# Network: pooling mixer, attention, convolution module, and feed-forward blocks

A Trainium2 kernel in raw Bass, and a series of changes to it. Each change is traced through the code, then its result is given.

The kernel holds the residual `res` in SBUF as eight feature tiles of 512 tokens and runs the layers in sequence, each phase built from weight units that the sync engine streams into the four slots of `raw`. After the pooling phase, the scalar engine copies each unit into a high part `whi`, the vector engine subtracts to get the low part `wlo`, and the tensor engine multiplies in three passes through `three`. In the `ain` phase, each of eight feature tiles gets a gated input in `hc`, and its 31 convolution taps are shared out: the tensor engine uses diagonal matrices, the scalar engine fills `tapped`, and the vector engine does its own and late taps before `collect` sums them into `hv`. Buffers that live only in one phase share the `overlay` region. Each engine has its own instruction stream, and counted semaphores such as `chain_done`, `acc_free`, `conv_done` and `hc_ready` order them.

## The inputs

The reference program's inputs, by name, type and shape:

~~~text
x: float32 [1, 512, 1024]
pool_w: float32 [1, 4, 256, 256]
pool_b: float32 [1, 4, 256]
pool_scale: float32 [1, 1024]
attn_w_qkv: float32 [1, 1024, 1536]
attn_b_qkv: float32 [1, 1536]
attn_sinks: float32 [1, 16]
attn_w_o: float32 [1, 1024, 1024]
norm_mix: float32 [2, 1024]
norm_ffn: float32 [2, 1024]
ffn_w_in: float32 [2, 1024, 5632]
ffn_conv_w: float32 [2, 3, 5632]
ffn_conv_b: float32 [2, 5632]
ffn_w_out: float32 [2, 2816, 1024]
norm_f: float32 [1024]
mix_norm_2: float32 [1, 1024]
mlp_norm_2: float32 [1, 1024]
mlp_w1_2: float32 [1, 1024, 4096]
mlp_w2_2: float32 [1, 4096, 1024]
a_w_in_2: float32 [1, 1024, 2048]
a_b_in_2: float32 [1, 2048]
a_conv_w_2: float32 [1, 31, 1024]
a_conv_b_2: float32 [1, 1024]
a_ln_g_2: float32 [1, 1024]
a_ln_b_2: float32 [1, 1024]
a_w_out_2: float32 [1, 1024, 1024]
a_b_out_2: float32 [1, 1024]
b_w_in_2: float32 [0, 1024, 3072]
b_conv_w_2: float32 [0, 3, 1024]
b_w_out_2: float32 [0, 1024, 1024]
c_w_qkv_2: float32 [0, 1024, 3072]
c_q_norm_2: float32 [0, 64]
c_k_norm_2: float32 [0, 64]
c_w_f_2: float32 [0, 1024, 16]
c_b_f_2: float32 [0, 16]
c_w_out_2: float32 [0, 1024, 1024]
d_w_in_2: float32 [0, 1024, 3072]
d_w_g1_2: float32 [0, 1024, 16]
d_w_g2_2: float32 [0, 16, 512]
d_b_g_2: float32 [0, 512]
d_o_norm_2: float32 [0, 256]
d_w_out_2: float32 [0, 1024, 1024]
~~~

## The kernel

This version passes the check below. Parts that the changes do not touch are left out, as marked.

~~~python
from contextlib import ExitStack
import numpy as np
import concourse.bass as bass
from concourse import mybir
F32 = mybir.dt.float32
F32R = mybir.dt.float32r
ALU = mybir.AluOpType
ACT = mybir.ActivationFunctionType
AX_X = mybir.AxisListType.X
P = 128
D = 1024
T = 512
C = D // P
NBLK = T // P
EPS = 1e-6
WINDOWS = (2, 4, 8, 16)
PAD = max(WINDOWS)
HEADS, KV, HD = 16, 4, 64
REP = HEADS // KV
FF_PAIRS = 2816 // P
FF_PARTS = (8, 8, 6)
MLP_PARTS = (8, 8, 8, 8)
TAPS = 31
PE_TAPS = (8, 7, 6, 6, 6, 6, 11, 12)
DIAGS = 3
POOL_TAPS = (11, 11, 11, 11, 11, 11, 10, 5)
LATE_TAPS = (4, 5, 6, 6, 6, 6, 1, 0)
PARTS = 6
SLOTS = 4
AHEAD = 3
KT = 8
MASKED = -1.0e30
OVERLAY = 17584
MIX_STEPS = 16
VEC_PARTS = [("pool_b", C), ("pool_scale", C), ("g_mix0", C), ("g_mix1", C), ("g_ffn0", C), ("g_ffn1", C),
             ("g_final", C), ("g_mix2", C), ("g_mlp2", C), ("b_qkv", 12), ("b_in", 2 * C), ("conv_b", C),
             ("ln_g", C), ("ln_b", C), ("b_out", C), ("sinks", HEADS), ("glu", 2 * FF_PAIRS * 8),
             ("conv_w", C * TAPS)]
VEC = {}
# ... lines 40 to 43 left out
VEC_COLS = _at
CST_DIST, CST_INV, CST_ID = 0, 2 * P, 2 * P + PAD
CST_COLS = CST_ID + P
SLOPE = [float(np.float32(2.0 ** (-8.0 / HEADS * (h + 1)))) for h in range(HEADS)]
QKV_ORDER = (8, 10, 0, 1, 2, 3, 9, 11, 4, 5, 6, 7)
FIRST_UNITS = 6
STEPS = [(pr, n, ih) for pr in range(2) for n in range(NBLK) for ih in range(2)]
QKV_SLOT_TILES, WO_SLOT_TILES = 7, 8
WO_SLOT = 7
WO_HALVES = [(kh, th, c) for kh in range(2) for th in range(2) for c in range(C)]
SPLIT_SLOT = {0: (9,), 1: (10,), 2: (11,), 4: (12,), 5: (13,), 6: (14,), 7: (15,), 12: (16,), 13: (17,), 14: (18,), 15: (19,)}
QKV_EVICT_SLOT = {1: 6, 3: 8}
QKV_EVICT_EARLY = {3: 7, 5: 9, 6: 10, 7: 11}
QKV_OUT_SLOT = {2: 6, 3: 7, 4: 8, 5: 9, 6: 10, 7: 11}
V1_SLOT = 4
HALF_SLOT = 16
class Phase:
    def __init__(self, name, weights, units, tiles, unit, chain):
        self.name, self.weights, self.units, self.tiles = name, weights, units, tiles
        self.unit, self.chain = unit, chain
        self.end_chain = chain + (2 * units if name == "pool" else units)
def plan(w):
    phases, unit, chain = {}, 0, 0
    def add(name, weights, units, tiles):
        nonlocal unit, chain
        phases[name] = ph = Phase(name, weights, units, tiles, unit, chain)
        unit, chain = unit + units, ph.end_chain
# ... lines 71 to 89 left out
def row(t, c):
    if isinstance(c, int):
        return t[:, c, :]
    return t[:, bass.ds(c, 1), :].rearrange("p o n -> p (o n)")
def col(t, e):
    return t[:, e:e + 1] if isinstance(e, int) else t[:, bass.ds(e, 1)]
# ... lines 96 to 106 left out
def build(nc, xT, vec_in, cst_in, w_in, out):
    ph, UNITS, CHAINS = plan(w_in)
    order = list(ph.values())
    with ExitStack() as ctx:
        def sb(name, shape, dt=F32, scope=ctx):
            return scope.enter_context(nc.sbuf_tensor(name, shape, dt))
        def sem(name):
            return ctx.enter_context(nc.semaphore(name))
# ... lines 115 to 133 left out
            qkvT = sb("qkvT", [P, 12, T], F32, own)
            olo = sb("olo", [P, C, T], F32R, own)
            vt = sb("vt", [P, NBLK, 2, P], F32, own)
            prob = sb("prob", [P, 3, REP, 2 * P], F32, own)
            pT = sb("pT", [P, 2, 2, REP * P], F32, own)
            stat = sb("stat", [P, 6, NBLK * KV, REP], F32, own)
        with ExitStack() as own:
            ylo = sb("ylo", [P, C, T], F32R, own)
            yhi = sb("yhi", [P, C, T], F32R, own)
        with ExitStack() as own:
            hv = sb("hv", [P, C, T], F32, own)
            hc = sb("hc", [P, 2, TAPS - 1 + T], F32, own)
            dg = sb("dg", [P, DIAGS, max(PE_TAPS) * P], F32, own)
            tapped = sb("tapped", [P, PARTS, T], F32, own)
        sb("overlay", [P, OVERLAY])
        res = sb("res", [P, C, T])
        raw = sb("raw", [P, SLOTS, KT * P])
        vec = sb("vec", [P, VEC_COLS])
        cst = sb("cst", [P, CST_COLS])
        ones = sb("ones", [P, P])
        eps = sb("eps", [P, 5])
        gfm = sb("gfm", [P, C])
        pbs = sb("pbs", [P, C])
        q_scale = sb("q_scale", [P, C])
        r1 = sb("r1", [P, T])
# ... lines 159 to 166 left out
        bank = [ctx.enter_context(nc.psum_tensor(f"bank{b}", [P, T], F32)) for b in range(8)]
# ... lines 168 to 211 left out
        max_steps = sem("max_steps")
        exp_done = sem("exp_done")
        den_steps = sem("den_steps")
        pT_done = sem("pT_done")
        pT_ready = sem("pT_ready")
        pv_done = sem("pv_done")
        p_scaled = sem("p_scaled")
        o_hi = sem("o_hi")
        o_lo = sem("o_lo")
        x2_ready = sem("x2_ready")
        sig_ready = sem("sig_ready")
        hc_ready = sem("hc_ready")
        diag_ready = sem("diag_ready")
        conv_done = sem("conv_done")
        tapped_ready = sem("tapped_ready")
        tapped_steps = sem("tapped_steps")
        tap_steps = sem("tap_steps")
        late_steps = sem("late_steps")
        hv_ready = sem("hv_ready")
        mean_done = sem("mean_done")
        xc_ready = sem("xc_ready")
        xcsq_ready = sem("xcsq_ready")
        early_pair = sem("early_pair")
        late_sums = sem("late_sums")
        sqsum_done = sem("sqsum_done")
# ... lines 237 to 242 left out
        def v(name, e=0):
            return col(vec, VEC[name] + e)
        qb, qs = pbs, q_scale
        dist = cst[:, CST_DIST:CST_DIST + 2 * P]
        def o_at(t, s):
            pr, n, ih = STEPS[s]
            return t[:, 4 * pr:4 * pr + 4, n * P:(n + 1) * P].rearrange("p (h i) q -> p h i q", h=2)[:, :, ih, :]
        def wo_unit_end(j):
            return WO_HALVES[j][1] == 1 and WO_HALVES[j][2] % 2 == 1
        def wo_ends(j):
            return sum(wo_unit_end(i) for i in range(j + 1))
        def wait_wo_evicted(eng, j):
            if wo_unit_end(j):
                eng.wait_ge(acc_free, ph["wo"].chain + wo_ends(j))
            else:
                eng.wait_ge(wo_free, j + 1 - wo_ends(j))
        def square_of(c):
            return sq[:, c] if c < 2 else tmp[:, c - 2] if c < 6 else gate[:, c - 6]
        on = slice(PAD, PAD + P + PAD)
        NORMS = ["pool", "ffn0", "qkv", "ffn1", "ain", "mlp"]
        GAIN = {"pool": "g_mix0", "ffn0": "g_ffn0", "qkv": "g_mix1", "ffn1": "g_ffn1", "mlp": "g_mlp2"}
        X = {"ffn0": 0, "qkv": C, "ffn1": 2 * C, "ain": 4 * C, "mlp": 5 * C}
        SS = {"ffn0": 1, "qkv": 10, "ffn1": 19, "ain": 36, "mlp": 36 + 17}
        SQ = {"ffn0": 0, "qkv": 8, "ffn1": 16, "ain": 32, "mlp": 48}
        ND = {"ffn0": 0, "qkv": 1, "ffn1": 2, "ain": 3, "mlp": 5}
        RR = {"pool": 0, "ffn0": 1, "qkv": 2, "ffn1": 3, "ain": 4, "mlp": 7}
        pair0, act0 = {}, {}
        pairs = acts = 0
        for name in ph:
            kind, _, part = name.rpartition("_up")
            if kind.startswith("ffn"):
                pair0[name], act0[name] = pairs, acts
# ... lines 275 to 278 left out
        def used(unit):
            return 2 * unit + 2 if isinstance(unit, int) and unit < 4 else unit + 5
        def loads(base, i, k):
            return 16 * (i + (base + k) // SLOTS + 1)
        block = ctx.enter_context(nc.Block())
        @block.sync
        def _(sp):
# ... lines 286 to 300 left out
            def load_qkv(p, e):
                sp.wait_ge(lo_done, p.unit + e - SLOTS + 1)
                sp.dma_start(raw[:, e % SLOTS, :], p.weights[QKV_ORDER[e]]).then_inc(w_loaded[e % SLOTS], 16)
            def load_wo(p, e):
                kh, c = e // SLOTS, 2 * (e % SLOTS)
                sp.wait_ge(lo_done, p.unit + e - SLOTS + 1)
                sp.dma_start(raw[:, e % SLOTS, :].rearrange("p (c n) -> p c n", c=2),
                             p.weights[c:c + 2, :, 4 * kh * P:4 * (kh + 1) * P].rearrange("c p n -> p c n"))\
                    .then_inc(w_loaded[e % SLOTS], 16)
# ... lines 310 to 316 left out
            for c in range(C):
                sp.wait_ge(acc_free, last.chain + c + 1)
                sp.dma_start(out[:, c, :], res[:, c, :]).then_inc(stored, 16)
            sp.wait_ge(stored, 16 * C)
# ... lines 321 to 370 left out
        def _(pe):
            def three(out_, hi, lo, mh, ml, first, last):
                nc.tensor.matmul(out_, hi, mh, start=first, stop=False)
                nc.tensor.matmul(out_, hi, ml, start=False, stop=False)
                return nc.tensor.matmul(out_, lo, mh, start=False, stop=last)
# ... lines 376 to 400 left out
            def sum_features(name, which=0):
                adds = 17 if name in ("ain", "ffn1") else 9
                pe.wait_ge(ssum_ready, SS[name] + adds)
                if which == 0:
                    pe.wait_ge(rms_ready, RR[name])
                nc.tensor.matmul(norm[which][:], ones[:], ssum[:, which, :], start=True, stop=True)\
                    .then_inc(norm_done, 1)
# ... lines 408 to 417 left out
            def down(name, buf, acts_before):
                p = ph[name]
                pe.wait_ge(act_lo, acts_before + p.tiles)
                run(pe, lambda i: [chain(p, i, k, ahi[:, buf], alo[:, buf]) for k in range(SLOTS)],
                    C // SLOTS)
            def feed_forward(kind, parts):
                for q in range(len(parts)):
                    project(f"{kind}_up{q}", kind if q == 0 else None)
                    if q:
                        down(f"{kind}_down{q - 1}", (q - 1) % 2, act0[f"{kind}_up{q - 1}"])
                q = len(parts) - 1
                down(f"{kind}_down{q}", q % 2, act0[f"{kind}_up{q}"])
# ... lines 430 to 480 left out
            def keys(n):
                return P if n == 0 else 0
# ... lines 483 to 529 left out
            def qkv_tile(x):
# ... lines 531 to 536 left out
                if t == C - 1:
                    mm.then_inc(chain_done, 1)
            def wo_tile(x):
                j, t = x // 4, x % 4
# ... lines 541 to 546 left out
                if t == 0:
                    pe.wait_ge(lo_done, unit + 1)
                    pe.wait_ge(o_lo, 8 * kh + 4 * th + 4)
                    if j < 2:
                        pe.wait_ge(acc_free, wo.chain - 1 + j)
                    elif last_pass and c in (2, 3):
                        pe.wait_ge(biased, REP * len(STEPS))
                    else:
                        wait_wo_evicted(pe, j - 4 if last_pass and c >= 4 else j - 2)
                mm = three(at[:, 0:2 * P], whi[:, k, w], wlo[:, k, w], ohi[:, 4 * kh + t, tok_],
                           olo[:, 4 * kh + t, tok_], t == 0, t == 3)
                if t == 3:
                    mm.then_inc(chain_done if wo_unit_end(j) else wo_done, 1)
            qkv_left, wo_left = iter(range(8 * (12 - FIRST_UNITS))), iter(range(4 * len(WO_HALVES)))
            def dense(s):
# ... lines 562 to 583 left out
                    value_transposes(1)
                if s >= 3:
                    values(s - 3)
                if s:
                    dense(s)
            for x in wo_left:
                wo_tile(x)
            wait_wo_evicted(pe, len(WO_HALVES) - 3)
            feed_forward("ffn1", FF_PARTS)
            p = ph["ain"]
            def convolve(c):
                b = c % 2
                pe.wait_ge(hc_ready, c + 2)
                pe.wait_ge(diag_ready, c + 1)
                if c >= 2:
                    pe.wait_ge(hv_ready, c - 1)
                for k in range(PE_TAPS[c]):
                    w = slice(k * P, (k + 1) * P)
                    mm = nc.tensor.matmul(bank[6 + b][:], dg[:, c % DIAGS, w], hc[:, b, k:k + T],
                                          start=(k == 0), stop=(k == PE_TAPS[c] - 1))
                mm.then_inc(conv_done, 1)
            def feature_sum(c):
                if c == 0:
                    pe.wait_ge(rms_ready, RR["ain"] + 2)
                pe.wait_ge(hv_ready, c + 1)
                mm = nc.tensor.matmul(norm[0][:], ones[:], hv[:, c, :], start=(c == 0), stop=(c == C - 1))
                if c == C - 1:
                    mm.then_inc(mean_done, 1)
            for c in range(C):
                if c == 0:
                    first_chains("ain", "ain")
                for k in (2 * (c % 2), 2 * (c % 2) + 1) if c else ():
# ... lines 616 to 628 left out
            pe.wait_ge(lo_done, p.unit + 2)
            pe.wait_ge(acc_free, p.chain - 2)
            for t in range(C):
                pe.wait_ge(ln_lo, t + 1)
                w = slice(t * P, (t + 1) * P)
                for k in range(2):
                    mm = three(acc[k][:], whi[:, k, w], wlo[:, k, w], yhi[:, t, :], ylo[:, t, :],
                               t == 0, t == C - 1)
                    if t == C - 1:
                        mm.then_inc(chain_done, 1)
            for k in range(2, p.units):
                chain(p, k // SLOTS, k % SLOTS, yhi, ylo)
            feed_forward("mlp", MLP_PARTS)
        @block.scalar
        def _(act):
            def split_hi(base, i, k, tiles=KT):
                if isinstance(i, int) and base + SLOTS * i + k >= UNITS:
                    return
                s, unit = k % SLOTS, base + SLOTS * i + k
                act.wait_ge(w_loaded[s], loads(base, i, k))
                if not (isinstance(unit, int) and unit < SLOTS):
                    act.wait_ge(chain_done, used(unit - SLOTS))
                nc.scalar.activation(whi[:, s, 0:tiles * P], raw[:, s, 0:tiles * P], ACT.Copy)\
                    .then_inc(hi_done, 1)
            def prepare(name, c, buf, reads_done):
# ... lines 654 to 659 left out
                if reads_done:
                    act.wait_ge(chain_done, reads_done)
                nc.scalar.activation(row(xh, c), row(res, c), ACT.Copy, scale=gain).then_inc(xh_ready, 1)
                if name == "ain":
# ... lines 664 to 668 left out
            def root(name, which=0):
                act.wait_ge(norm_done, ND[name] + 1)
                nc.scalar.activation(rms[:], norm[which][:], ACT.Sqrt, scale=1.0 / D, bias=eps[:, 0:1])\
                    .then_inc(rms_ready, 1)
            def finish(name, norm_name, reads_done):
                p = ph[name]
                def step(i):
                    for k in range(SLOTS):
                        split_hi(p.unit, i, k + AHEAD)
                        act.wait_ge(acc_free, p.chain + SLOTS * i + k + 1)
                        prepare(norm_name, SLOTS * i + k, k % 2, reads_done)
                run(act, step, C // SLOTS)
            def plain(name, peel_last=False):
                p = ph[name]
                run(act, lambda i: [split_hi(p.unit, i, k + AHEAD) for k in range(SLOTS)], p.units // SLOTS,
                    peel_last=peel_last)
# ... lines 685 to 721 left out
            def feed_forward(kind, parts, layer, next_norm):
                n = len(parts)
                for q in range(n):
                    up = f"{kind}_up{q}"
                    free = ph[f"{kind}_down{q - 2}"].end_chain if q >= 2 else ph[up].chain
                    if kind == "mlp":
                        mlp_up(up, q % 2, kind if q == 0 else None, free)
                    else:
                        ffn_up(up, layer, q % 2, kind if q == 0 else None, free)
                    if q:
                        plain(f"{kind}_down{q - 1}")
                if next_norm:
                    finish(f"{kind}_down{n - 1}", next_norm, ph[f"{kind}_up{n - 1}"].end_chain)
                else:
                    plain(f"{kind}_down{n - 1}", peel_last=True)
# ... lines 737 to 747 left out
            def square(c):
                if c % 2 == 0:
                    act.wait_ge(x_in[c // 2], 16)
                nc.scalar.activation(square_of(c), res[:, c, :], ACT.Square).then_inc(squared, 1)
            def weigh_pooled(g):
                act.wait_ge(w_loaded[g], 16)
                nc.scalar.activation(wg[:, g, 0, :].rearrange("p (o n) -> p o n", o=2),
                                     raw[:, g, 0:4 * P].rearrange("p (o t n) -> p o t n", o=2, t=2)[:, :, 0, :],
                                     ACT.Copy, scale=v("g_mix0", 2 * g)).then_inc(hi_done, 1)
            def bias_residual(c):
                act.wait_ge(chain_done, 2 * (c // 2) + 2)
                nc.scalar.activation(res[:, c, :], res[:, c, :], ACT.Identity, bias=col(pbs, c))\
                    .then_inc(res_biased, 1)
            def weigh_mixed(b):
                nc.scalar.activation(mixed[:, b], mix[:, 1 if b == 0 else 0], ACT.Copy, scale=rinv4[:, b:b + 1])\
                    .then_inc(mixed_act, 1)
# ... lines 764 to 799 left out
            def copy_v(pr):
                act.wait_ge(vT_done, pr + 1)
                nc.scalar.activation(vt[:, :, pr, :], bank[7][:].rearrange("p (n d) -> p n d", n=NBLK),
                                     ACT.Copy).then_inc(v_ready, 1)
# ... lines 804 to 811 left out
            def copy_pT(s):
# ... lines 813 to 816 left out
                for b in range(b0, 2):
                    last = nc.scalar.activation(pT[:, s % 2, b, :], bank[4 + b][:], ACT.Copy)
                last.then_inc(pT_ready, 1)
            def out_hi(s):
                act.wait_ge(pv_done, s + 1)
                nc.scalar.activation(o_at(ohi, s), bank[6][:, 0:2 * P].rearrange("p (j q) -> p j q", j=2), ACT.Copy)\
                    .then_inc(o_hi, 1)
            def prepare_half(m):
                th, c = divmod(m, C)
                at = slice(th * 2 * P, (th + 1) * 2 * P)
                wait_wo_evicted(act, len(WO_HALVES) - 2 * C + m)
                act.wait_ge(ssum_ready, SS["ffn1"] + m)
                act.wait_ge(chain_done, ph["qkv"].end_chain)
                nc.scalar.activation(xh[:, c, at], res[:, c, at], ACT.Copy, scale=v("g_ffn1", c)).then_inc(xh_ready, 1)
                nc.scalar.activation(sq[:, m % 2, at], res[:, c, at], ACT.Square).then_inc(sq_ready, 1)
            last = len(STEPS) - 1
# ... lines 833 to 850 left out
                for m in SPLIT_SLOT.get(s, ()):
                    split_hi(p.unit, 0, m)
                if s <= last:
                    exps(s)
                if s >= HALF_SLOT:
                    prepare_half(2 * (s - HALF_SLOT))
                    prepare_half(2 * (s - HALF_SLOT) + 1)
            for m in range(2 * (last + 4 - HALF_SLOT), 2 * C):
                if m in (C + 1, C + 3, C + 5):
                    split_hi(wo.unit, 0, C + (m - C) // 2)
                prepare_half(m)
            feed_forward("ffn1", FF_PARTS, 1, "ain")
            p = ph["ain"]
            def diagonals(c):
                if c >= DIAGS:
                    act.wait_ge(conv_done, c - DIAGS + 1)
                for k in range(PE_TAPS[c]):
                    last = nc.scalar.activation(dg[:, c % DIAGS, k * P:(k + 1) * P], ident, ACT.Copy,
                                                scale=v("conv_w", c * TAPS + k))
                last.then_inc(diag_ready, 1)
            def products(c, ks):
                for k in ks:
                    n = sum(POOL_TAPS[:c]) + k
                    if n >= PARTS:
                        m = n - PARTS
                        cm = next(j for j in range(C) if m < sum(POOL_TAPS[:j + 1]))
                        act.wait_ge(tapped_steps, sum(POOL_TAPS[:cm]) - cm + max(m - sum(POOL_TAPS[:cm]), 1))
                    tap = PE_TAPS[c] + k
                    nc.scalar.activation(tapped[:, n % PARTS, :], hc[:, c % 2, tap:tap + T], ACT.Identity,
                                         scale=v("conv_w", c * TAPS + tap),
                                         bias=v("conv_b", c) if k == 0 else 0.0).then_inc(tapped_ready, 1)
            nc.scalar.activation(eps[:, 3:4], eps[:, 0:1], ACT.Sqrt)
            for c in range(C):
                if c < C - 1:
                    split_hi(p.unit, 0, 2 * c + AHEAD)
                if c == 0:
                    act.wait_ge(rinv_ready, 6)
                    nc.scalar.activation(rms[:], rinv[:], ACT.Sqrt, scale=1.0 / D, bias=eps[:, 1:2])\
                        .then_inc(rms_ready, 1)
                    nc.scalar.activation(r1[:], norm[0][:], ACT.Sqrt, scale=1.0 / D, bias=eps[:, 0:1])\
                        .then_inc(rms_ready, 1)
                    diagonals(0)
                act.wait_ge(acc_free, p.chain + 2 * c + 2)
                nc.scalar.activation(gate[:, c % 2, :], tmp[:, 2 * (c % 2) + 1, :], ACT.Sigmoid,
                                     bias=v("b_in", C + c)).then_inc(sig_ready, 1)
                if c < C - 1:
                    split_hi(p.unit, 0, 2 * c + 1 + AHEAD)
                if 1 <= c < C - 1:
                    products(c - 1, range(PARTS, POOL_TAPS[c - 1]))
                act.wait_ge(hc_ready, c + 2)
                if c == C - 1:
                    products(c - 1, range(PARTS, POOL_TAPS[c - 1]))
                products(c, range(min(PARTS, POOL_TAPS[c])))
                if c + 1 < C:
                    diagonals(c + 1)
                else:
                    split_hi(p.unit, 0, 2 * c + AHEAD)
                    split_hi(p.unit, 0, 2 * c + 1 + AHEAD)
            products(C - 1, range(PARTS, POOL_TAPS[C - 1]))
            nc.scalar.activation(eps[:, 4:5], eps[:, 0:1], ACT.Sqrt)
            for c in range(C):
                act.wait_ge(xc_ready, c + 1)
                nc.scalar.activation(square_of(c), hv[:, c, :], ACT.Square).then_inc(xcsq_ready, 1)
            act.wait_ge(sqsum_done, 2)
            nc.scalar.activation(rms[:], norm[1][:], ACT.Sqrt, scale=1.0 / D, bias=eps[:, 0:1]).then_inc(rms_ready, 1)
            for c in range(C):
                act.wait_ge(ln_scaled, c + 1)
                nc.scalar.activation(hv[:, c, :], hv[:, c, :], ACT.Silu, scale=v("ln_g", c), bias=v("ln_b", c))\
                    .then_inc(ln_silu, 1)
                act.wait_ge(ln_silu, c + 1)
                nc.scalar.activation(yhi[:, c, :], hv[:, c, :], ACT.Copy).then_inc(ln_hi, 1)
            finish("aout", "mlp", ph["ain"].end_chain)
            feed_forward("mlp", MLP_PARTS, None, None)
        @block.vector
        def _(dve):
            V = nc.vector
            def split_lo(base, i, k, tiles=KT):
                if isinstance(i, int) and base + SLOTS * i + k >= UNITS:
                    return
                s = k % SLOTS
                dve.wait_ge(hi_done, base + SLOTS * i + k + 1)
                V.tensor_tensor(wlo[:, s, 0:tiles * P], raw[:, s, 0:tiles * P],
                                whi[:, s, 0:tiles * P].bitcast(F32), ALU.subtract).then_inc(lo_done, 1)
            def prepare(name, c):
                gain = col(gfm, c) if name == "ain" else v(GAIN[name], c)
                dve.wait_ge(xh_ready, X[name] + c + 1)
                V.scalar_tensor_tensor(row(xl, c), row(res, c), gain, row(xh, c).bitcast(F32),
                                       op0=ALU.mult, op1=ALU.subtract).then_inc(xl_ready, 1)
            def invert(name, k0):
                dve.wait_ge(rms_ready, RR[name] + 1)
                V.reciprocal(rinv[:], rms[:]).then_inc(rinv_ready, 1)
                if name in SS:
                    V.memset(ssum[:], 0.0).then_inc(ssum_ready, 1)
                dve.wait_ge(rinv_ready, k0)
            def add_residual(p, i, k):
                c = SLOTS * i + k
                dve.wait_ge(chain_done, p.chain + c + 1)
                V.tensor_tensor(row(res, c), acc[k][:], row(res, c), ALU.add).then_inc(acc_free, 1)
            def finish(name, norm_name, out_bias=None):
                p = ph[name]
                def step(i):
                    for k in range(SLOTS):
                        c = SLOTS * i + k
                        if out_bias:
                            V.scalar_tensor_tensor(row(res, c), row(res, c), v("g_final", c), r1[:],
                                                   op0=ALU.mult, op1=ALU.mult).then_inc(x2_ready, 1)
                            dve.wait_ge(x2_ready, c + 1)
                            dve.wait_ge(chain_done, p.chain + c + 1)
                            V.scalar_tensor_tensor(row(res, c), acc[k][:], v(out_bias, c), row(res, c),
                                                   op0=ALU.add, op1=ALU.add).then_inc(acc_free, 1)
# ... lines 961 to 967 left out
                def step(i):
                    for k in range(SLOTS):
                        split_lo(p.unit, i, k + AHEAD)
                        add_residual(p, i, k)
                run(dve, step, C // SLOTS, peel_last=peel_last)
            def ffn_up(name, layer, buf, first, rinv_count):
                p = ph[name]
                pair_base, act_base, q0 = pair0[name], act0[name], pair0[name] % FF_PAIRS
                def step(i):
                    for b in range(2):
# ... lines 978 to 986 left out
                        for shift, done, before in ((1, tap1_done, tap2_done), (0, tap0_done, tap1_done)):
                            for j in range(2):
                                k = 2 * b + j
                                dve.wait_ge(before, 2 * pair + j + 1)
                                V.scalar_tensor_tensor(tmp[:, k, :], u[:, k, shift:shift + T],
                                                       col(vec, par + 4 * j + shift), tmp[:, k, :],
                                                       op0=ALU.mult, op1=ALU.add).then_inc(done, 1)
                        split_lo(p.unit, i, 2 * b + 1 + AHEAD)
                        dve.wait_ge(gate_ready, pair + 1)
# ... lines 996 to 1002 left out
            def mlp_up(name, buf, first, rinv_count):
                p, act_base = ph[name], act0[name]
                def step(i):
                    for k in range(SLOTS):
# ... lines 1007 to 1009 left out
                        a = act_base + SLOTS * i + k
                        dve.wait_ge(chain_done, p.chain + SLOTS * i + k + 1)
                        V.tensor_tensor(u[:, k, 2:2 + T], acc[k][:], rinv[:], ALU.mult).then_inc(acc_free, 1)
                        dve.wait_ge(acc_free, p.chain + SLOTS * i + k + 1)
                        V.scalar_tensor_tensor(tmp[:, k, :], u[:, k, 2:2 + T], 0.0, u[:, k, 2:2 + T],
                                               op0=ALU.max, op1=ALU.mult).then_inc(prod_ready, 1)
                        dve.wait_ge(act_hi, a + 1)
                        V.tensor_tensor(row(alo[:, buf], SLOTS * i + k), tmp[:, k, :],
# ... lines 1018 to 1020 left out
            def feed_forward(kind, parts, layer, next_norm, rinv_count):
                n = len(parts)
                for q in range(n):
                    if kind == "mlp":
                        mlp_up(f"{kind}_up{q}", q % 2, kind if q == 0 else None, rinv_count)
                    else:
                        ffn_up(f"{kind}_up{q}", layer, q % 2, kind if q == 0 else None, rinv_count)
                    if q:
                        plain_down(f"{kind}_down{q - 1}")
                if next_norm:
                    finish(f"{kind}_down{n - 1}", next_norm)
                else:
                    plain_down(f"{kind}_down{n - 1}", peel_last=True)
            V.memset(ones[:], 1.0)
            V.memset(eps[:, 0:1], EPS)
            V.memset(eps[:, 1:2], EPS * EPS)
            V.memset(u[:, :, 0:2], 0.0)
            V.memset(pick[:], 0.0)
            V.memset(near[:], 0.0).then_inc(near_steps, 1)
            dve.wait_ge(near_steps, 1)
            for b in range(NBLK):
                made = V.memset(pick[:, b, b:b + 1], 1.0)
            made.then_inc(setup, 1)
            V.memset(ssum[:, 0, :], 0.0).then_inc(ssum_ready, 1)
            V.memset(ssum[:, 1, :], 0.0).then_inc(ssum_ready, 1)
            for m in range(C):
                for half in range(2):
                    h = C * (m // REP) + REP * half + m % REP
                    made = V.memset(qs[HD * half:HD * (half + 1), m:m + 1], HD ** -0.5 / SLOPE[h])
            made.then_inc(q_scales, 1)
            dve.wait_ge(head_loaded, 16)
            V.tensor_tensor(pbs[:], vec[:, VEC["pool_b"]:VEC["pool_b"] + C],
                            vec[:, VEC["pool_scale"]:VEC["pool_scale"] + C], ALU.mult)
            V.tensor_tensor(gfm[:], vec[:, VEC["g_final"]:VEC["g_final"] + C],
                            vec[:, VEC["g_mix2"]:VEC["g_mix2"] + C], ALU.mult).then_inc(setup, 1)
            def weigh_pooled(g):
                dve.wait_ge(hi_done, g + 1)
                V.tensor_scalar(wg[:, g, 1, :].rearrange("p (o n) -> p o n", o=2),
                                raw[:, g, 0:4 * P].rearrange("p (o t n) -> p o t n", o=2, t=2)[:, :, 1, :],
                                v("g_mix0", 2 * g + 1), None, ALU.mult).then_inc(lo_done, 1)
            def pair_squares(g):
                dve.wait_ge(squared, 2 * g + 2)
                V.tensor_tensor(square_of(2 * g), square_of(2 * g), square_of(2 * g + 1), ALU.add)\
                    .then_inc(pair_summed, 1)
            def evict_pooled(n):
                g, h = divmod(n, 2)
                dve.wait_ge(chain_done, n + 1)
                V.tensor_copy(zT[:, g, 2 * h:2 * h + 2, :], acc[n % 4][:].rearrange("p (b d) -> p b d", b=2))\
                    .then_inc(acc_free, 1)
            def window_weights():
                dve.wait_ge(near_steps, 6)
                for g, win in enumerate(WINDOWS):
                    V.scalar_tensor_tensor(mix[:, 0, g, :], near[:, g + 1, on], 1.0 / win, near[:, 0, on],
                                           op0=ALU.mult, op1=ALU.subtract).then_inc(mix_steps, 1)
                for g, win in enumerate(WINDOWS):
                    e = win - 1
                    V.tensor_tensor(mix[:, 1, g, 0:e], near[:, g + 1, PAD:PAD + e], cst[:, CST_INV:CST_INV + e],
                                    ALU.mult).then_inc(mix_steps, 1)
                dve.wait_ge(mix_steps, 8)
                for g, win in enumerate(WINDOWS):
# ... lines 1081 to 1084 left out
            def weigh_mixed(b):
                V.tensor_scalar(mixed[:, b], mix[:, 0], rinv4[:, b:b + 1], None, ALU.mult).then_inc(mixed_dve, 1)
            def add_pooled(c):
                dve.wait_ge(mean_ready, c + 1)
                dve.wait_ge(res_biased, c + 1)
                V.scalar_tensor_tensor(res[:, c, :], bank[4 + c % 4][:], v("pool_scale", c), res[:, c, :],
                                       op0=ALU.mult, op1=ALU.add).then_inc(pooled, 1)
            weigh_pooled(0)
            weigh_pooled(1)
# ... lines 1094 to 1124 left out
            def qkv_evict(u):
                dve.wait_ge(chain_done, p.chain + u + 1)
                if u >= SLOTS:
                    dve.wait_ge(qkv_ready, u - SLOTS + 1)
                V.tensor_tensor(tmp[:, u % SLOTS, :], acc[u % SLOTS if u < FIRST_UNITS else u % 2][:], rinv[:],
                                ALU.mult).then_inc(acc_free, 1)
# ... lines 1131 to 1150 left out
            def denominators(s):
                dve.wait_ge(exp_done, s + 1)
                V.tensor_tensor(stat[:, 4, s, :], stat[:, 3, s, :], stat[:, 4, s, :], ALU.add).then_inc(den_steps, 1)
                dve.wait_ge(den_steps, 2 * s + 1)
                V.reciprocal(stat[:, 5, s, :], stat[:, 4, s, :]).then_inc(den_steps, 1)
            def out_lo(s):
                dve.wait_ge(o_hi, s + 1)
                V.tensor_tensor(o_at(olo, s), bank[6][:, 0:2 * P].rearrange("p (j q) -> p j q", j=2),
                                o_at(ohi, s).bitcast(F32), ALU.subtract).then_inc(o_lo, 1)
            def prepare_half(m):
                th, c = divmod(m, C)
                at = slice(th * 2 * P, (th + 1) * 2 * P)
                dve.wait_ge(xh_ready, X["ffn1"] + m + 1)
                V.scalar_tensor_tensor(xl[:, c, at], res[:, c, at], v("g_ffn1", c), xh[:, c, at].bitcast(F32),
                                       op0=ALU.mult, op1=ALU.subtract).then_inc(xl_ready, 1)
            def wo_add(j):
                kh, th, c = WO_HALVES[j]
                if wo_unit_end(j):
                    dve.wait_ge(chain_done, wo.chain + wo_ends(j))
                else:
                    dve.wait_ge(wo_done, j + 1 - wo_ends(j))
                at = acc[j % 2 + 2 * (kh == 1 and th == 1 and c % 4 >= 2)]
                half = res[:, c, th * 2 * P:(th + 1) * 2 * P]
                V.tensor_tensor(half, at[:, 0:2 * P], half, ALU.add)\
                    .then_inc(acc_free if wo_unit_end(j) else wo_free, 1)
            last = len(STEPS) - 1
            dve.wait_ge(vec_loaded, 16)
            dve.wait_ge(cst_loaded, 16)
            dve.wait_ge(q_scales, 1)
            V.tensor_tensor(qb[:], vec[:, VEC["b_qkv"]:VEC["b_qkv"] + C], qs[:], ALU.mult)\
                .then_inc(q_scales, 1)
            for m in range(FIRST_UNITS):
                split_lo(p.unit, 0, m + AHEAD)
# ... lines 1184 to 1203 left out
                if s >= HALF_SLOT:
                    prepare_half(2 * (s - HALF_SLOT))
                    prepare_half(2 * (s - HALF_SLOT) + 1)
            wo_add(2 * (last + 3 - WO_SLOT) + 1)
            for m in range(2 * (last + 4 - HALF_SLOT), 2 * C):
                if m >= C:
                    wo_add(len(WO_HALVES) - 2 * C + m)
                    if m in (C + 1, C + 3, C + 5):
                        split_lo(wo.unit, 0, C + (m - C) // 2)
                prepare_half(m)
            feed_forward("ffn1", FF_PARTS, 1, "ain", 4)
            p = ph["ain"]
            V.memset(hc[:, :, 0:TAPS - 1], 0.0).then_inc(hc_ready, 1)
            LATE_START = 2
            def own_taps(c):
                return range(PE_TAPS[c] + POOL_TAPS[c], TAPS - LATE_TAPS[c])
            def late_taps(c):
                return range(TAPS - LATE_TAPS[c], TAPS)
            def own_tap(c, n, k):
                x, w = hc[:, c % 2, k:k + T], v("conv_w", c * TAPS + k)
                if n == 0:
                    V.tensor_scalar(taps[:], x, w, None, ALU.mult).then_inc(tap_steps, 1)
                    return
                dve.wait_ge(tap_steps, sum(len(own_taps(j)) for j in range(c)) + n)
                V.scalar_tensor_tensor(hv[:, c, :] if n == len(own_taps(c)) - 1 else taps[:], x, w, taps[:],
                                       op0=ALU.mult, op1=ALU.add).then_inc(tap_steps, 1)
            def late_tap(c, n, k):
                x, w, at = hc[:, c % 2, k:k + T], v("conv_w", c * TAPS + k), bank[6 + c % 2][:]
                if n == 0:
                    dve.wait_ge(conv_done, c + 1)
                else:
                    dve.wait_ge(late_steps, sum(LATE_TAPS[:c]) + c + n)
                V.scalar_tensor_tensor(at, x, w, at, op0=ALU.mult, op1=ALU.add).then_inc(late_steps, 1)
            def collect(c):
                dve.wait_ge(tapped_steps, sum(POOL_TAPS[:c + 1]) - c - 1)
                dve.wait_ge(tap_steps, sum(len(own_taps(j)) for j in range(c + 1)))
                V.tensor_tensor(hv[:, c, :], prod[:, c % 2, :], hv[:, c, :], ALU.add).then_inc(late_steps, 1)
                dve.wait_ge(late_steps, sum(LATE_TAPS[:c + 1]) + c + 1)
                dve.wait_ge(conv_done, c + 1)
                V.tensor_tensor(hv[:, c, :], bank[6 + c % 2][:], hv[:, c, :], ALU.add).then_inc(hv_ready, 1)
            for c in range(C):
                b = c % 2
                if c == 0:
                    split_lo(p.unit, 0, AHEAD)
                    dve.wait_ge(norm_done, ND["ain"] + 2)
                    V.tensor_scalar(rinv[:], norm[0][:], EPS, None, ALU.mult).then_inc(rinv_ready, 1)
                    dve.wait_ge(rinv_ready, 5)
                    V.tensor_tensor(rinv[:], norm[1][:], rinv[:], ALU.add).then_inc(rinv_ready, 1)
                    V.memset(ssum[:], 0.0).then_inc(ssum_ready, 1)
                    dve.wait_ge(rms_ready, RR["ain"] + 1)
                    V.reciprocal(rinv[:], rms[:]).then_inc(rinv_ready, 1)
                    dve.wait_ge(rinv_ready, 7)
                for j in range(2):
                    k = 2 * b + j
                    dve.wait_ge(chain_done, p.chain + 2 * c + j + 1)
                    V.tensor_tensor(tmp[:, k, :], acc[k][:], rinv[:], ALU.mult).then_inc(acc_free, 1)
                if 0 < c < C - 1:
                    split_lo(p.unit, 0, 2 * c + AHEAD)
                dve.wait_ge(sig_ready, c + 1)
                if c >= 2:
                    dve.wait_ge(tapped_ready, sum(POOL_TAPS[:c - 1]))
                    dve.wait_ge(conv_done, c - 1)
                V.scalar_tensor_tensor(hc[:, b, TAPS - 1:TAPS - 1 + T], tmp[:, 2 * b, :], v("b_in", c),
                                       gate[:, b, :], op0=ALU.add, op1=ALU.mult).then_inc(hc_ready, 1)
                dve.wait_ge(hc_ready, c + 2)
                own, late = own_taps(c), late_taps(c - 1) if c else []
                for n in range(max(len(own), len(late) + LATE_START)):
                    if n < len(own):
                        own_tap(c, n, own[n])
                    if n == 2 and c < C - 1:
                        split_lo(p.unit, 0, 2 * c + 1 + AHEAD)
                    if 0 <= n - LATE_START < len(late):
                        late_tap(c - 1, n - LATE_START, late[n - LATE_START])
                if c:
                    collect(c - 1)
            collect(C - 1)
            split_lo(p.unit, 0, 2 * C - 2 + AHEAD)
            dve.wait_ge(mean_done, 1)
            for c in range(C):
                V.scalar_tensor_tensor(hv[:, c, :], norm[0][:], -1.0 / D, hv[:, c, :],
                                       op0=ALU.mult, op1=ALU.add).then_inc(xc_ready, 1)
            for n, (c, e) in enumerate(((4, 5), (6, 7), (4, 6))):
                dve.wait_ge(xcsq_ready, 6 if n == 0 else C)
                if n == 2:
# ... lines 1288 to 1290 left out
            dve.wait_ge(rms_ready, RR["mlp"])
            V.reciprocal(rinv[:], rms[:]).then_inc(rinv_ready, 1)
            dve.wait_ge(rinv_ready, 8)
            for c in range(C):
                V.tensor_tensor(hv[:, c, :], hv[:, c, :], rinv[:], ALU.mult).then_inc(ln_scaled, 1)
                if c >= 2:
                    dve.wait_ge(ln_hi, c - 1)
                    V.tensor_tensor(ylo[:, c - 2, :], hv[:, c - 2, :], yhi[:, c - 2, :].bitcast(F32),
                                    ALU.subtract).then_inc(ln_lo, 1)
            for c in (C - 2, C - 1):
                dve.wait_ge(ln_hi, c + 1)
# ... lines 1302 to 1307 left out
def _units(w):
    k, n = w.shape
    return np.ascontiguousarray(w.reshape(k // P, P, n // P, P).transpose(2, 1, 0, 3).reshape(n // P, P, k))
def _cols(v_):
    return v_.reshape(-1, P).T
def kernel(**inputs):
# ... lines 1314 to 1328 left out
    def by_head(t):
        return t.reshape(t.shape[:-1] + (HEADS, HD))[..., heads, :].reshape(t.shape)
# ... lines 1331 to 1361 left out
    aps = {k: nc.dram_tensor(k, t.shape, F32, kind="ExternalInput").ap() for k, t in arrays.items()}
    out = nc.dram_tensor("outT", (P, C, T), F32, kind="ExternalOutput").ap()
# ... lines 1364 to 1368 left out
~~~

## The check

Each version is built for the chip and then run in the instruction-level simulator with its race detector on. The run must end, and the outputs must be finite and agree with the reference within bounds. A version can fail by a data race (a PSUM bank conflict among them), a semaphore race, a deadlock, NaN or inf, wrong values, a read of memory that it has not written, or a refusal by the build. The simulator fills memory that was never written with NaN and refuses most reads of bytes that still belong to an earlier tile.

## Change 1, to the kernel above

~~~diff
--- before.py
+++ after.py
@@ -21,8 +21,7 @@
 FF_PARTS = (8, 8, 6)
 MLP_PARTS = (8, 8, 8, 8)
 TAPS = 31
-PE_TAPS = (8, 7, 6, 6, 6, 6, 11, 12)
-DIAGS = 3
+PE_TAPS = (9, 8, 7, 7, 7, 7, 12, 13)
 POOL_TAPS = (11, 11, 11, 11, 11, 11, 10, 5)
 LATE_TAPS = (4, 5, 6, 6, 6, 6, 1, 0)
 PARTS = 6
@@ -143,7 +142,12 @@
         with ExitStack() as own:
             hv = sb("hv", [P, C, T], F32, own)
             hc = sb("hc", [P, 2, TAPS - 1 + T], F32, own)
-            dg = sb("dg", [P, DIAGS, max(PE_TAPS) * P], F32, own)
+            hch = sb("hch", [P, 2, TAPS - 1 + T], F32R, own)
+            hcl = sb("hcl", [P, 2, TAPS - 1 + T], F32R, own)
+            dgh = sb("dgh", [P, 2, max(PE_TAPS) * P], F32R, own)
+            dgl = sb("dgl", [P, 2, max(PE_TAPS) * P], F32R, own)
+            cwh = sb("cwh", [P, C * TAPS], F32R, own)
+            cwl = sb("cwl", [P, C * TAPS], F32, own)
             tapped = sb("tapped", [P, PARTS, T], F32, own)
         sb("overlay", [P, OVERLAY])
         res = sb("res", [P, C, T])
@@ -221,6 +225,9 @@
         x2_ready = sem("x2_ready")
         sig_ready = sem("sig_ready")
         hc_ready = sem("hc_ready")
+        hch_ready = sem("hch_ready")
+        hcl_ready = sem("hcl_ready")
+        taps_split = sem("taps_split")
         diag_ready = sem("diag_ready")
         conv_done = sem("conv_done")
         tapped_ready = sem("tapped_ready")
@@ -593,14 +600,14 @@
             p = ph["ain"]
             def convolve(c):
                 b = c % 2
-                pe.wait_ge(hc_ready, c + 2)
+                pe.wait_ge(hcl_ready, c + 1)
                 pe.wait_ge(diag_ready, c + 1)
                 if c >= 2:
                     pe.wait_ge(hv_ready, c - 1)
                 for k in range(PE_TAPS[c]):
                     w = slice(k * P, (k + 1) * P)
-                    mm = nc.tensor.matmul(bank[6 + b][:], dg[:, c % DIAGS, w], hc[:, b, k:k + T],
-                                          start=(k == 0), stop=(k == PE_TAPS[c] - 1))
+                    mm = three(bank[6 + b][:], dgh[:, b, w], dgl[:, b, w], hch[:, b, k:k + T],
+                               hcl[:, b, k:k + T], k == 0, k == PE_TAPS[c] - 1)
                 mm.then_inc(conv_done, 1)
             def feature_sum(c):
                 if c == 0:
@@ -860,13 +867,18 @@
                     split_hi(wo.unit, 0, C + (m - C) // 2)
                 prepare_half(m)
             feed_forward("ffn1", FF_PARTS, 1, "ain")
+            nc.scalar.activation(cwh[:], vec[:, VEC["conv_w"]:VEC["conv_w"] + C * TAPS], ACT.Copy)\
+                .then_inc(taps_split, 1)
             p = ph["ain"]
             def diagonals(c):
-                if c >= DIAGS:
-                    act.wait_ge(conv_done, c - DIAGS + 1)
+                if c >= 2:
+                    act.wait_ge(conv_done, c - 1)
                 for k in range(PE_TAPS[c]):
-                    last = nc.scalar.activation(dg[:, c % DIAGS, k * P:(k + 1) * P], ident, ACT.Copy,
-                                                scale=v("conv_w", c * TAPS + k))
+                    e = c * TAPS + k
+                    nc.scalar.activation(dgh[:, c % 2, k * P:(k + 1) * P], ident, ACT.Copy,
+                                         scale=cwh[:, e:e + 1].bitcast(F32))
+                    last = nc.scalar.activation(dgl[:, c % 2, k * P:(k + 1) * P], ident, ACT.Copy,
+                                                scale=cwl[:, e:e + 1])
                 last.then_inc(diag_ready, 1)
             def products(c, ks):
                 for k in ks:
@@ -889,6 +901,7 @@
                         .then_inc(rms_ready, 1)
                     nc.scalar.activation(r1[:], norm[0][:], ACT.Sqrt, scale=1.0 / D, bias=eps[:, 0:1])\
                         .then_inc(rms_ready, 1)
+                    act.wait_ge(taps_split, 2)
                     diagonals(0)
                 act.wait_ge(acc_free, p.chain + 2 * c + 2)
                 nc.scalar.activation(gate[:, c % 2, :], tmp[:, 2 * (c % 2) + 1, :], ACT.Sigmoid,
@@ -898,6 +911,9 @@
                 if 1 <= c < C - 1:
                     products(c - 1, range(PARTS, POOL_TAPS[c - 1]))
                 act.wait_ge(hc_ready, c + 2)
+                if c >= 2:
+                    act.wait_ge(conv_done, c - 1)
+                nc.scalar.activation(hch[:, c % 2, :], hc[:, c % 2, :], ACT.Copy).then_inc(hch_ready, 1)
                 if c == C - 1:
                     products(c - 1, range(PARTS, POOL_TAPS[c - 1]))
                 products(c, range(min(PARTS, POOL_TAPS[c])))
@@ -1213,6 +1229,9 @@
                 prepare_half(m)
             feed_forward("ffn1", FF_PARTS, 1, "ain", 4)
             p = ph["ain"]
+            dve.wait_ge(taps_split, 1)
+            V.tensor_tensor(cwl[:], vec[:, VEC["conv_w"]:VEC["conv_w"] + C * TAPS], cwh[:].bitcast(F32),
+                            ALU.subtract).then_inc(taps_split, 1)
             V.memset(hc[:, :, 0:TAPS - 1], 0.0).then_inc(hc_ready, 1)
             LATE_START = 2
             def own_taps(c):
@@ -1262,7 +1281,6 @@
                 dve.wait_ge(sig_ready, c + 1)
                 if c >= 2:
                     dve.wait_ge(tapped_ready, sum(POOL_TAPS[:c - 1]))
-                    dve.wait_ge(conv_done, c - 1)
                 V.scalar_tensor_tensor(hc[:, b, TAPS - 1:TAPS - 1 + T], tmp[:, 2 * b, :], v("b_in", c),
                                        gate[:, b, :], op0=ALU.add, op1=ALU.mult).then_inc(hc_ready, 1)
                 dve.wait_ge(hc_ready, c + 2)
@@ -1272,6 +1290,10 @@
                         own_tap(c, n, own[n])
                     if n == 2 and c < C - 1:
                         split_lo(p.unit, 0, 2 * c + 1 + AHEAD)
+                    if n == (4 if 0 < c < C - 1 else 0):
+                        dve.wait_ge(hch_ready, c + 1)
+                        V.tensor_tensor(hcl[:, b, :], hc[:, b, :], hch[:, b, :].bitcast(F32), ALU.subtract)\
+                            .then_inc(hcl_ready, 1)
                     if 0 <= n - LATE_START < len(late):
                         late_tap(c - 1, n - LATE_START, late[n - LATE_START])
                 if c:
~~~

The change splits the convolution taps and `hc` into high and low parts, feeds them to `three`, and moves a `conv_done` wait from the vector engine to the scalar engine. Two things are to be checked: whether `hch` and `hcl` are rewritten only after `convolve(c - 2)` has read them, and whether the enlarged set of buffers stays within `OVERLAY` without overlapping live data.

`convolve` reads `hch` and `hcl` through `three`, and its last matmul raises `conv_done`. The Trainium skill's TensorE page says that matmuls complete in program order, so `conv_done` at `c - 1` means `convolve(c - 2)` has finished reading. The scalar engine waits for that value before copying into `hch[:, c % 2, :]`. The vector engine writes `hcl` after `dve.wait_ge(hch_ready, c + 1)`, which that copy posts, so it inherits the order. There are 7 own taps up to `c` = 5, then 8 and 13, so `n` = 4 or 0 occurs once per `c` and `hcl_ready` reaches `c + 1`. As the tensor engine no longer reads `hc`, `tapped_ready` and the earlier `hch_ready` wait cover its remaining readers on the scalar engine.

The scope takes 4096 + 3 × 1084 + 2 × 3328 + 2 × 248 + 3072 = 17572 words. `OVERLAY` is 17584, and rounding each buffer up to 32 bytes gives exactly 17584. The first new write, `cwh`, follows `finish`, which waits for `acc_free` on all eight chains of the last `ffn1` down projection, so no chain still reads the older tenants.

Verdict: it passes the check.

Result: the version passed the check.

## Change 2, on top of change 1

~~~diff
--- before.py
+++ after.py
@@ -901,7 +901,6 @@
                         .then_inc(rms_ready, 1)
                     nc.scalar.activation(r1[:], norm[0][:], ACT.Sqrt, scale=1.0 / D, bias=eps[:, 0:1])\
                         .then_inc(rms_ready, 1)
-                    act.wait_ge(taps_split, 2)
                     diagonals(0)
                 act.wait_ge(acc_free, p.chain + 2 * c + 2)
                 nc.scalar.activation(gate[:, c % 2, :], tmp[:, 2 * (c % 2) + 1, :], ACT.Sigmoid,
~~~

The change removes the scalar engine's wait for `taps_split` to reach 2 before `diagonals(0)`. Two things are to be checked: whether the remaining waits, such as the one on `rinv_ready`, order the vector engine's write of `cwl` before `diagonals` reads it, and whether the scalar engine's own write of `cwh` is complete before it is read as a scale.

The vector engine writes `cwl` straight after its `ffn1` phase. Behind that write, on the same queue, come the `hc` memset, `split_lo(p.unit, 0, AHEAD)` and the two `rinv` instructions. `rinv_ready` stands at 4 on entry, so `V.tensor_scalar(rinv[:], norm[0][:], EPS, None, ALU.mult)` posts 5. `V.tensor_tensor(rinv[:], norm[1][:], rinv[:], ALU.add)` posts 6, after a wait for 5. The Trainium skill's PSUM page states that the VectorE queue is strict FIFO, and the instruction that posts 6 stands behind the `cwl` write on it. `act.wait_ge(rinv_ready, 6)` stands before `diagonals(0)`, so `cwl` is complete when its columns are read.

The scalar engine's write of `cwh` posts `taps_split` 1. The vector engine waits for that 1 before it reads `cwh` to form `cwl`. The chain therefore runs from `cwh` through `taps_split`, `cwl` and `rinv_ready` to `diagonals(0)`, and it covers the scalar engine's read of its own result. Later `diagonals` calls follow on the same queue. The deleted wait asked for an order that `rinv_ready` already gives.

Verdict: it passes the check.

Result: the version passed the check.

## Change 3, on top of change 2

~~~diff
--- before.py
+++ after.py
@@ -600,7 +600,7 @@
             p = ph["ain"]
             def convolve(c):
                 b = c % 2
-                pe.wait_ge(hcl_ready, c + 1)
+                pe.wait_ge(hc_ready, c + 2)
                 pe.wait_ge(diag_ready, c + 1)
                 if c >= 2:
                     pe.wait_ge(hv_ready, c - 1)
@@ -910,9 +910,6 @@
                 if 1 <= c < C - 1:
                     products(c - 1, range(PARTS, POOL_TAPS[c - 1]))
                 act.wait_ge(hc_ready, c + 2)
-                if c >= 2:
-                    act.wait_ge(conv_done, c - 1)
-                nc.scalar.activation(hch[:, c % 2, :], hc[:, c % 2, :], ACT.Copy).then_inc(hch_ready, 1)
                 if c == C - 1:
                     products(c - 1, range(PARTS, POOL_TAPS[c - 1]))
                 products(c, range(min(PARTS, POOL_TAPS[c])))
@@ -1228,9 +1225,6 @@
                 prepare_half(m)
             feed_forward("ffn1", FF_PARTS, 1, "ain", 4)
             p = ph["ain"]
-            dve.wait_ge(taps_split, 1)
-            V.tensor_tensor(cwl[:], vec[:, VEC["conv_w"]:VEC["conv_w"] + C * TAPS], cwh[:].bitcast(F32),
-                            ALU.subtract).then_inc(taps_split, 1)
             V.memset(hc[:, :, 0:TAPS - 1], 0.0).then_inc(hc_ready, 1)
             LATE_START = 2
             def own_taps(c):
~~~

The change removes the scalar engine's copy into `hch` and the vector engine's subtraction into `cwl`, and makes `convolve` wait on `hc_ready` instead of `hcl_ready`. Two things are to be checked: whether `cwl`, `hch` and `hcl` are all written before `diagonals` and `convolve` read them, and whether `hch_ready` reaches the `c + 1` that the vector engine waits for.

In the version it starts from, `cwl` is written by one vector subtraction, which the diff deletes; `diagonals` still reads `scale=cwl[:, e:e + 1]`. The scalar engine reaches `diagonals(0)` after `act.wait_ge(rinv_ready, 6)`, and the vector engine still posts that sixth count, so nothing holds it back. The first tap's `dgh` copy reads `cwh`, which is ordered: the scalar engine's `split_hi` after it posts `hi_done`, `split_lo` waits for that, and `rinv_ready` follows. The next instruction reads `cwl`. Its bytes lie in the overlay, which earlier phases used, and nothing has been written to them as `cwl`. The simulator refuses that read; a chip would put stale words into `dgl`.

`hch_ready` lost its increment together with the copy, while the vector engine still waits for it to reach 1 at `c` = 0. That second fault comes later: the wait stands behind `dve.wait_ge(sig_ready, c + 1)`, and the Sigmoid that posts `sig_ready` is queued after `diagonals(0)`. `convolve(0)` would read unwritten `hch` and `hcl`, but it waits for `diag_ready` from the end of the same `diagonals(0)`. The read of `cwl` is met first.

Verdict: it reads memory that it has not written, or goes out of bounds.

Result: the version read memory that it had not written, or went out of bounds.

~~~text
RuntimeError: Attempt to read data for sbuf tensor cwl (id: 36) accessed memory that's potentially conflicting with
  - alo (line 111, 
~~~
